# A change to a kernel

A Trainium2 kernel in Tile. Each change is traced through the code before it is run; then its result is given, and at the end why.

## The inputs

From the reference program:

~~~python
D_MODEL = 1024
BATCH = 1
SEQ = 512
DEPTH = 2
HEAD_DIM = 64
N_HEADS = D_MODEL // HEAD_DIM
SB_HEADS = N_HEADS // 2
NSA_HEADS = N_HEADS - SB_HEADS
NSA_KV_GROUPS = 2
FOX_HEADS = N_HEADS
CMP_LEN = 32
CMP_STRIDE = 16
SEL_LEN = 64
SEL_TOP = 16
WINDOW = 512
N_BRANCH = 3
Q_BLOCK = 128
ROPE_THETA = 500000.0
ROT_DIM = HEAD_DIM // 4
D_FF = 256 * ((8 * D_MODEL // 3 + 255) // 256)
CONV_WIDTH = 3
NORM_EPS = 1e-6
N_EVEN = (DEPTH + 1) // 2
N_ODD = DEPTH // 2
SB_W = SB_HEADS * HEAD_DIM
NSA_QW = NSA_HEADS * HEAD_DIM
NSA_KVW = NSA_KV_GROUPS * HEAD_DIM
EVEN_SPLITS = (SB_W, SB_W, SB_W, NSA_QW) + (NSA_KVW,) * 6 + (NSA_HEADS * N_BRANCH,)
EVEN_IN = sum(EVEN_SPLITS)
FOX_W = FOX_HEADS * HEAD_DIM
ODD_SPLITS = (FOX_W, FOX_W, FOX_W, FOX_HEADS)
ODD_IN = sum(ODD_SPLITS)
kernel_name = 'hybrid_stickbreak_nsa_fox_convffn'
_drawn_inputs = setup_inputs
def setup_inputs(seed: int = 0) -> dict:
    key = jax.random.key(seed)
    k = jax.random.split(key, 17)
    def nrm(kk, shape, scale):
        return jax.random.normal(kk, shape, jnp.float32) * scale
    d = D_MODEL
    lc = CMP_LEN * HEAD_DIM
    return {
        'x': nrm(k[0], (BATCH, SEQ, d), 1.0),
        'attn_norm': 1.0 + nrm(k[1], (DEPTH, d), 0.02),
        'ffn_norm': 1.0 + nrm(k[2], (DEPTH, d), 0.02),
        'ev_w_in': nrm(k[3], (N_EVEN, d, EVEN_IN), d ** -0.5),
        'ev_cmp_pos_k': nrm(k[4], (N_EVEN, CMP_LEN, HEAD_DIM), 0.2),
        'ev_cmp_pos_v': nrm(k[5], (N_EVEN, CMP_LEN, HEAD_DIM), 0.2),
        'ev_cmp_w_k': nrm(k[6], (N_EVEN, lc, HEAD_DIM), lc ** -0.5),
        'ev_cmp_w_v': nrm(k[7], (N_EVEN, lc, HEAD_DIM), lc ** -0.5),
        'ev_w_out': nrm(k[8], (N_EVEN, SB_W + NSA_QW, d), (SB_W + NSA_QW) ** -0.5),
        'od_w_in': nrm(k[9], (N_ODD, d, ODD_IN), d ** -0.5),
        'od_b_f': 2.0 + nrm(k[10], (N_ODD, FOX_HEADS), 0.5),
        'od_w_out': nrm(k[11], (N_ODD, FOX_W, d), FOX_W ** -0.5),
        'ffn_w_in': nrm(k[12], (DEPTH, d, 2 * D_FF), d ** -0.5),
        'ffn_conv_w': nrm(k[13], (DEPTH, CONV_WIDTH, D_FF), CONV_WIDTH ** -0.5),
        'ffn_conv_b': nrm(k[14], (DEPTH, D_FF), 0.02),
        'ffn_w_out': nrm(k[15], (DEPTH, D_FF, d), D_FF ** -0.5),
        'final_norm': 1.0 + nrm(k[16], (d,), 0.02),
    }
def setup_inputs(seed=0):
    import zlib
    import numpy as np
    out = dict(_drawn_inputs(seed))
    spreads = {}
    factors = {'attn_norm': 3.165,
     'ffn_norm': 2.782,
     'ev_cmp_pos_k': 8.0,
     'ffn_conv_b': 4.187,
     'final_norm': 2.864}
    for name, (base, spread) in spreads.items():
        noise = np.random.default_rng([zlib.crc32(name.encode()), seed]).standard_normal(out[name].shape)
        drawn = base * np.exp(spread * noise) if base else spread * noise
        out[name] = jnp.asarray(drawn.astype(out[name].dtype))
    for name, factor in factors.items():
        out[name] = (out[name] * factor).astype(out[name].dtype)
    return out
~~~

## The kernel

This version passes the check below. Parts that the changes do not touch are left out, as marked.

~~~python
from contextlib import ExitStack
import numpy as np
import concourse.bass as bass
import concourse.tile as tile
from concourse import mybir
from concourse._compat import with_exitstack
F32 = mybir.dt.float32
F32R = mybir.dt.float32r
BF = mybir.dt.bfloat16
AF = mybir.ActivationFunctionType
ALU = mybir.AluOpType
AX = mybir.AxisListType
PSUM = bass.MemoryType.PSUM
P = 128
SEQ = 512
D = 1024
NK = D // P
NF = 22
NB = SEQ // P
NEG = -1.0e30
EPS = 1e-6
POFF = ({0: 0, 1: 512, 3: 896, 2: 1024}, {2: 1280, 0: 1536, 1: 2048, 3: 2432})
TGRP = (((0, 0),), ((0, 1), (0, 3)), ((0, 2), (1, 2)), ((1, 0),), ((1, 1), (1, 3)))
EOFF = [0, 128, 384, 768]
NPERM = [0, 4, 1, 5, 2, 6, 3, 7]
CORD = [0, 1, 4, 2, 5, 3, 6, 7]
class Fill:
    def __init__(self):
        self.q = []
    def add(self, *gens):
        self.q.extend([g, False] for g in gens)
    def _start(self, n):
        for it in self.q[:n]:
            if not it[1]:
                it[1] = True
                next(it[0])
    def step(self, n):
        while n > 0 and self.q:
            self._start(2)
            try:
                if next(self.q[0][0]) == "wait":
                    return
                n -= 1
            except StopIteration:
                self.q.pop(0)
    def all(self):
        while self.q:
            self.step(1)
    def get(self, d, key):
        while key not in d:
            self.step(1)
        return d[key]
def pipeline(pairs, fill, steps):
    p1 = p2 = None
    for n, h in enumerate(list(pairs) + [None, None]):
        s = [lambda: (h.S((3,)), h.S((2,))), lambda: h.N(2), lambda: (h.S((0, 1)), h.N(0))] if h is not None else [None] * 3
        t = [lambda k=k: p1.T(k) for k in range(5)] if p1 is not None else [None] * 5
        v = p2.V if p2 is not None else None
        xs = h.extra.S if h is not None and h.extra is not None else None
        xt = p1.extra.T if p1 is not None and p1.extra is not None else None
        if h is not None and h.slow:
            seq = [s[0], t[0], "fill", t[1], "fill", s[2], v, "fill", t[2], "fill", t[3], "fill", t[4], "fill", xt]
        else:
            seq = [s[0], t[0], "fill", s[1], s[2], v, t[1], "fill", xs, t[2], "fill", t[3], "fill", t[4], "fill", xt]
        f, nf, done, m = steps(n), seq.count("fill"), 0, 0
        for a in seq:
            if a == "fill":
                m += 1
                want = f * m // nf
                fill.step(want - done)
                done = want
            elif a is not None:
                a()
        p2, p1 = p1, h
@with_exitstack
def trunk(ctx, tc, A):
    nc = tc.nc
    pe, act, dve, pool, sp = nc.tensor, nc.scalar, nc.vector, nc.gpsimd, nc.sync
    EP = ctx.enter_context
    cp = EP(tc.tile_pool(name="cp", bufs=1))
    xp = EP(tc.tile_pool(name="xp", bufs=1))
    wp = EP(tc.tile_pool(name="wp", bufs=2))
    pp = EP(tc.tile_pool(name="pp", bufs=2, space=PSUM))
    def mm(out, l, r, st, sp_):
        pe.matmul(out, l, r, start=st, stop=sp_)
    def s_banks():
        return pp.tile([P, 2, SEQ], F32, tag="s", bufs=2, name="s")
    def s_bank():
        return s_banks()[:, 0]
    def table(last=None):
        if last is None:
            return act.preload_act_table_set("natural_log_exp_and_others").ins
        with tc.issue_after(last):
            return act.preload_act_table_set("natural_log_exp_and_others").ins
    silu = []
    X, XX = [], []
    def load_x(first=False):
        X.clear()
        XX.clear()
        for c in range(0, NK, 2):
            t = xp.tile([P, 2, SEQ], F32, tag=f"x{c // 2}", name=f"x{c // 2}")
            XX.append(t)
            for h in range(2):
                (act if first and c + h in (0, 2) else sp).dma_start(t[:, h], A["x"][c + h])
                X.append(t[:, h])
    def spare(n, shape, name, dt=F32):
        return xp.tile(shape, dt, tag=f"x{n}", name=name)
    XH = [xp.tile([P, SEQ], F32R, name=f"xh{c}") for c in range(NK)]
    XL = [xp.tile([P, SEQ], F32R, name=f"xl{c}") for c in range(NK)]
    ng = cp.tile([P, 5, NK], F32, name="ng")
    rstd = cp.tile([P, SEQ], F32, name="rstd")
    rtok = cp.tile([P, NB], F32, name="rtok")
    ident = cp.tile([P, P], F32, name="ident")
    maskb = []
    mk = cp.tile([P, SEQ], F32, name="mk")
    ones = cp.tile([P, P], F32, name="ones")
    conv = cp.tile([P, 2, NF, 4], F32, name="conv")
    mask32 = wp.tile([P, 2, 2, P], F32, tag="sq", bufs=2, name="mask32")
    def load_consts(pool0):
        maskb.append(pool0.tile([P, 2, 2, P], BF, name="maskb"))
        for t, n in ((ones, "ones"), (ident, "ident"), (mask32, "mask2"), (mk, "mk"), (conv, "conv")):
            sp.dma_start(t, A[n])
        pool.tensor_copy(maskb[0], mask32)
    def warm():
        z = wp.tile([P, SEQ], BF, tag="sq", bufs=2, name="zero")
        pool.memset(z, 0.0)
        ps = pp.tile([P, SEQ], F32, tag="t", bufs=1, name="t")
        for n in range(12):
            mm(ps, z[:, 0:P], z, n == 0, n == 11)
    def weights(src, shape, alloc=None, pieces=1):
        w = wp.tile(shape, F32, tag="wraw", bufs=2, name="wraw")
        if pieces > 1:
            h = wp.tile(shape, F32R, tag="whi", bufs=2, name="whi")
            l = wp.tile(shape, F32R, tag="wlo", bufs=2, name="wlo")
            n = shape[1] // pieces
            for c in range(0, shape[1], n):
                sp.dma_start(w[:, c:c + n], src[:, c:c + n])
            return h, l, w
        sp.dma_start(w, src)
        if alloc is not None:
            h, l = alloc(shape)
        else:
            h = wp.tile(shape, F32R, tag="whi", bufs=2, name="whi")
            l = wp.tile(shape, F32R, tag="wlo", bufs=2, name="wlo")
        act.copy(h, w)
        dve.tensor_sub(l, w, h.bitcast(F32))
        return h, l
    def unit(src, use, ps=None, hl=None):
        h, l = weights(src, [P, NK, P]) if hl is None else hl
        yield
        ps = pp.tile([P, SEQ], F32, tag="mm", bufs=2, name="mm") if ps is None else ps()
        for k in range(NK):
            mm(ps, h[:, k], XH[k], k == 0, False)
            mm(ps, l[:, k], XH[k], False, False)
            mm(ps, h[:, k], XL[k], False, k == NK - 1)
            if k == NK - 1:
                use(ps)
            yield
    def vgroup(srcs, n, use, allocs=(None, None)):
        ws = [weights(s, [P, NK // 2, n], a) for s, a in zip(srcs, allocs)]
        yield
        for tb in range(NB):
            t = slice(tb * P, tb * P + P)
            ps = pp.tile([P, SEQ], F32, tag="mm", bufs=2, name="mm")
            for k in range(NK):
                h, l = ws[k // 4]
                o = ps[:, 0:n]
                mm(o, XH[k][:, t], h[:, k % 4], k == 0, False)
                mm(o, XH[k][:, t], l[:, k % 4], False, False)
                mm(o, XL[k][:, t], h[:, k % 4], False, k == NK - 1)
                if k == NK - 1:
                    use(tb, ps)
                if k % 2 == 1:
                    yield
    ACC = [None]
    def squares(c, eng=pool):
        sq = wp.tile([P, SEQ], F32, tag="sq", bufs=2, name="sq")
        act.activation(sq, X[c], AF.Square)
        if c == 0:
            ACC[0] = cp.tile([P, SEQ], F32, tag="acc", name="acc")
            eng.tensor_copy(ACC[0], sq)
        else:
            eng.tensor_add(ACC[0], ACC[0], sq)
    def feed(c, layer):
        scale_x(c, layer)
        squares(c)
    def scale_x(c, layer):
        g = ng[:, layer, c:c + 1]
        act.activation(XH[c], X[c], AF.Copy, scale=g)
        dve.scalar_tensor_tensor(XL[c], X[c], g, XH[c].bitcast(F32), op0=ALU.mult, op1=ALU.subtract)
    eps = cp.tile([P, 1], F32, name="eps")
    pool.memset(eps, EPS)
    def inv_sqrt(r, ss, n):
        t = wp.tile([P, SEQ], F32, tag="sq", bufs=2, name="rs_t")
        u = wp.tile([P, SEQ], F32, tag="sq", bufs=2, name="rs_u")
        t, u = t[:, :n], u[:, :n]
        dve.tensor_scalar(t, ss, 1.0 / D, EPS, op0=ALU.mult, op1=ALU.add)
        act.activation(u, ss, AF.Ln, bias=eps, scale=1.0 / D)
        act.activation(r, u, AF.Exp, scale=-0.5)
        dve.tensor_mul(u, r, r)
        dve.scalar_tensor_tensor(u, t, -0.5, u, op0=ALU.mult, op1=ALU.mult)
        dve.scalar_tensor_tensor(r, u, 1.5, r, op0=ALU.add, op1=ALU.mult)
    def finish(fp, src, oh, ol):
# ... lines 204 to 206 left out
        for m in ms:
            own = lambda sh: tuple(fp.tile(sh, F32R, tag=f"{t}{sh[1]}", bufs=1, name=t) for t in ("fh", "fl"))
# ... lines 209 to 212 left out
        st = s_banks()
        def products(m, b, ps, ks):
            for k in ks:
                h, l = hw[m][k]
                o, t = ps[:, 0:width[b]], parts[b]
                mm(o, h, oh[k][:, t], k == 0, False)
                mm(o, l, oh[k][:, t], False, False)
                mm(o, h, ol[k][:, t], False, k == n - 1)
        def square(m, b, ps):
            t, w = parts[b], width[b]
            added.append(dve.tensor_add(X[m][:, t], X[m][:, t], ps[:, 0:w]).ins)
            sq = fp.tile([P, SEQ], F32, tag="sq2", bufs=4, name="sq")
            act.activation(sq[:, 0:w], X[m][:, t], AF.Square)
            return sq[:, 0:w]
        def scale(b, cs):
            t = parts[b]
            for c in cs:
                if c in ms:
                    dve.scalar_tensor_tensor(X[c][:, t], X[c][:, t], ng[:, 4, c:c + 1], rstd[:, t], op0=ALU.mult, op1=ALU.mult)
                else:
                    dve.tensor_mul(X[c][:, t], X[c][:, t], rstd[:, t])
                if c % 2 == 1:
                    (act if c in (1, 5) else sp).dma_start(A["out"][c - 1:c + 1, :, t].rearrange("c p s -> p c s"), XX[c // 2][:, :, t])
        sqs = {}
        added = []
        for b in range(2):
            for m in ms:
                ps = pp.tile([P, SEQ], F32, tag="mm", bufs=2, name="mm")
# ... lines 241 to 260 left out
    def norm_stats(tok):
        st = s_banks()
        ps, ps2 = st[:, 0], st[:, 1]
        mm(ps, ones, ACC[0], True, True)
        inv_sqrt(rstd, ps, SEQ)
        if tok:
            for tb in range(NB):
                mm(ps2[:, tb:tb + 1], ACC[0][:, tb * P:tb * P + P], ones[:, 0:1], True, True)
            inv_sqrt(rtok, ps2[:, :NB], NB)
    def evac(qp, ps, scale, tag, bufs):
        f = qp.tile([P, SEQ], F32, tag=tag, bufs=bufs, name=tag)
        if scale == 1.0:
            dve.tensor_mul(f, ps, rstd)
        else:
            dve.scalar_tensor_tensor(f, ps, scale, rstd, op0=ALU.mult, op1=ALU.mult)
        return f
    def put_v(vt, h0, nh, tb, ps, c0):
        src = ps[:, c0:c0 + nh * 64].rearrange("p (h d) -> p h d", d=64)
        act.activation(vt[:, h0:h0 + nh, tb], src, AF.Copy, scale=rtok[:, tb:tb + 1])
    HALF = (slice(0, 64), slice(64, 128))
    class Pair:
        slow = False
        def __init__(self, ap, q, k, vt, vh, get_o, first, last, bias=None, gate=None, extra=None, done=None):
            self.__dict__.update(locals())
            self.started = False
        def start(self):
            if self.started:
                return
            self.started = True
            self.q, self.k = self.q(), self.k()
            if self.bias is not None:
                self.bias = self.bias()
            self.e = self.ap.tile([P, 2, 1280], F32, tag="e", bufs=2, name="e")
            self.nm = self.ap.tile([P, 2, NB], F32, tag="nm", bufs=2, name="nm")
            self.dn = self.ap.tile([P, 2, NB], F32, tag="dn", bufs=2, name="dn")
        def scores(self, ii, more):
            self.start()
            ps = s_banks()
            for i in ii:
                w = P * (i + 1)
                o = EOFF[i] - EOFF[ii[0]]
                t = slice(i * P, i * P + P)
                for hd, r in enumerate(HALF):
                    mm(ps[:, hd, o:o + w], self.q[r, t], self.k[r, 0:w], True, more is None)
                if more is not None:
                    for hd, r in enumerate(HALF):
                        more(ps[:, hd, o:o + w], r, i)
            return ps
# ... lines 309 to 320 left out
        def N(self, b):
            dn = self.dn[:, :, b:b + 2]
            dve.reciprocal(dn, dn)
            if self.gate is not None:
                dve.tensor_mul(dn, dn, self.gate[:, :, b:b + 2])
            for i in (b + 1, b):
                for hd in range(2):
                    ei = self.e[:, hd, EOFF[i]:EOFF[i] + P * (i + 1)]
                    pool.tensor_scalar(ei, ei, self.dn[:, hd, i:i + 1], 1.0, op0=ALU.mult, op1=ALU.mult)
        def T(self, n):
            if n == 0:
                self.ph = self.ap.tile([P, 2560], F32, tag="ph", bufs=2, name="ph")
            ps = pp.tile([P, SEQ], F32, tag="t", bufs=1, name="t")
            for hd, j in TGRP[n]:
                for i in range(j, NB):
                    o = POFF[hd][j] - 512 * n + (i - j) * P
                    pe.transpose(ps[:, o:o + P], self.e[:, hd, EOFF[i] + j * P:EOFF[i] + j * P + P], ident)
            act.copy(self.ph[:, 512 * n:512 * n + 512], ps)
        def V(self):
            vt, o = self.vt(), self.get_o()
            for j in (0, 1, 3, 2):
                w = SEQ - j * P
                for hd, r in enumerate(HALF):
                    p0 = POFF[hd][j]
                    mm(o[r, j * P:SEQ], vt[:, self.vh + hd, j], self.ph[:, p0:p0 + w],
                       self.first and j == 0, self.last and j == 2)
            if self.done is not None:
                self.done(o)
    class SbPair(Pair):
        slow = True
        def S(self, ii):
            def more(ps, r, i):
                for n in range(2):
                    mm(ps[:, i * P:i * P + P], maskb[0][r, 0, n], maskb[0][r, 1, n], False, n == 1)
# ... lines 355 to 358 left out
            lt = self.ap.tile([P, 2, SEQ], F32, tag="lt", bufs=2, name="lt")
# ... lines 360 to 371 left out
        def N(self, b):
            pass
    def out_pair(of, oh, ol):
        act.copy(oh, of)
        dve.tensor_sub(ol, of, oh.bitcast(F32))
    def proj(m, srcs, oh, ol, use=None, ready=None):
        n = len(oh)
        ws = [(weights(src, [P, kn, P]), kn) for src, kn in srcs]
        yield
        while ready is not None and not ready():
            yield "wait"
        ps = pp.tile([P, SEQ], F32, tag="mm", bufs=2, name="mm")
        k = 0
        for (h, l), kn in ws:
            for kk in range(kn):
                mm(ps, h[:, kk], oh[k], k == 0, False)
                mm(ps, l[:, kk], oh[k], False, False)
                mm(ps, h[:, kk], ol[k], False, k == n - 1)
                k += 1
                if k == n:
                    dve.tensor_add(X[m], X[m], ps)
                    if use is not None:
                        use(m)
                yield
    def layer0():
        with ExitStack() as es:
            qp = es.enter_context(tc.tile_pool(name="qp0", bufs=2))
            ap = es.enter_context(tc.tile_pool(name="ap0", bufs=2))
            c0 = es.enter_context(tc.tile_pool(name="c0", bufs=1))
            rc = c0.tile([P, SEQ], F32, tag="rc", name="rc")
            rs = c0.tile([P, SEQ], F32, tag="rs", name="rs")
            OH = [c0.tile([P, SEQ], F32R, name=f"oh{c}") for c in range(4)]
            OL = [c0.tile([P, SEQ], F32R, name=f"ol{c}") for c in range(4)]
            def o_tiles(c):
                c = CORD.index(c)
                if c >= 4 and c % 2 == 0:
                    t = ap.tile([P, 4, SEQ], F32R, tag="vtA" if c == 4 else "vtB", bufs=1, name=f"o{c}")
                    for d in range(2):
                        OH.append(t[:, d])
                        OL.append(t[:, 2 + d])
                return OH[c], OL[c]
            gates = c0.tile([P, NB, 24], F32, name="gates")
            gate = c0.tile([P, 3, 8, NB], F32, name="gate")
            Q, K, VT = {}, {}, {}
            def rope(f):
                s = ap.tile([P, SEQ], F32, tag="swp", bufs=1, name="swp")
                pool.memset(s, 0.0)
                for b in (0, 64):
                    sp.dma_start(s[b:b + 8], f[b + 8:b + 16])
                    sp.dma_start(s[b + 8:b + 16], f[b:b + 8])
                dve.tensor_mul(f, f, rc)
                dve.tensor_mul(s, s, rs)
                dve.tensor_add(f, f, s)
            def q_use(key, rp):
                def use(ps):
                    f = evac(qp, ps, 0.125, "q", 3)
                    if rp:
                        rope(f)
                    Q[key] = f
                return use
            def k_use(key, rp, tag="k"):
                def use(ps):
                    f = evac(qp, ps, 1.0, tag, 2 if tag == "k" else 1)
                    if rp:
                        rope(f)
                    K[key] = f
                return use
            def v_use(key):
                def use(tb, ps):
                    if tb == 0:
                        tag = "vn" if key == "n" else "vt" + "AB"[key]
                        VT["new"] = ap.tile([P, 4, NB, 64], F32, tag=tag, bufs=1, name="vt")
                    put_v(VT["new"], 0, 4, tb, ps, 0)
                    if key == "n":
                        act.activation(gates[:, tb], ps[:, 256:280], AF.Exp, scale=nrt[:, tb:tb + 1])
                    if tb == NB - 1:
                        VT[key] = VT["new"]
                        if key == "n":
                            make_gates()
                return use
            U = A["wu0"]
            v_own = (lambda sh: (ap.tile(sh, F32R, tag="vhi", bufs=1, name="vhi"), ap.tile(sh, F32R, tag="vlo", bufs=1, name="vlo")), None)
            v_sp = [lambda sh, n=n: (spare(2 * n, sh, "vhi", F32R), spare(2 * n + 1, sh, "vlo", F32R)) for n in range(2)]
            def wv(g):
                a = A[f"wv0_{g}"]
                return [a[0], a[1]]
            OF = {}
            def new_o():
                o = pp.tile([P, SEQ], F32, tag="o", bufs=1, name="o")
                return o
            def pair_done(c):
                def done(o):
                    out_pair(o, *o_tiles(c))
                    OF[c] = True
                return done
            nrt = c0.tile([P, NB], F32, name="nrt")
            cm = c0.tile([P, NB, 32], F32, name="cm")
            cv = c0.tile([P, NB], F32, name="cv")
            fl = Fill()
            h, l, w = weights(U[0], [P, NK, P], pieces=4)
            act.dma_start(ng, A["ng"])
            load_x(True)
            table()
            warm()
# ... lines 476 to 482 left out
            def early_bank():
                if not early:
                    early.append(s_banks())
                early.append(True)
                return early[0][:, len(early) - 2]
            fl.add(unit(U[0], q_use(0, False), hl=(h, l)), unit(U[4], k_use(0, False)),
                   unit(U[1], q_use(1, False), early_bank), unit(U[5], k_use(1, False), early_bank),
                   vgroup(wv(0), 256, v_use(0), v_sp))
            fl._start(2)
            load_consts(c0)
            for c in range(NK):
                squares(c, dve)
            fl.step(NK - 1)
            fl._start(3)
            norm_stats(True)
            dve.tensor_scalar(nrt, rtok, -1.0, None, op0=ALU.mult)
            sp.dma_start(rc, A["ropec"])
            sp.dma_start(rs, A["ropes"])
            sp.dma_start(cm, A["cmask"])
            sp.dma_start(cv, A["cvalid"])
            fl.all()
            T2 = {}
            def c_use(key):
                def use(ps):
                    f = evac(qp, ps, 1.0, "k", 2)
                    t2 = spare(0 if key == "k" else 3, [P, 2, SEQ], "t2")
                    for g in range(2):
                        sp.dma_start(t2[0:64, g], f[g * 64:g * 64 + 64])
                        sp.dma_start(t2[64:128, g, 0:SEQ - 1], f[g * 64:g * 64 + 64, 1:SEQ])
                    pt = c0.tile([P, 16], F32, name="pos" + key)
                    sp.dma_start(pt, A["pos" + key])
                    wc = spare(1, [P, 16, 64], "wc")
                    sp.dma_start(wc, A["wc" + key])
                    gt = spare(2, [P, 16, 2, 31], "gt")
                    for g in range(2):
                        for half in range(2):
                            v = t2[:, g, half * 16:half * 16 + 496]
                            v = v.rearrange("p (c r two) -> p r c two", r=8, two=2)[:, :, :, 0]
                            b = pt[:, half * 8:half * 8 + 8].unsqueeze(2).to_broadcast([P, 8, 31])
                            dve.tensor_add(gt[:, half * 8:half * 8 + 8, g], v, b)
                    T2[key] = (gt, wc)
                return use
            def compress(key):
                yield
                gt, wc = T2[key]
                ps2 = pp.tile([P, SEQ], F32, tag="mm", bufs=2, name="mm")
                for lp in range(16):
                    gg = gt[:, lp].rearrange("p g c -> p (g c)")
                    if key == "k":
                        mm(ps2[0:64, 0:62], wc[:, lp], gg, lp == 0, lp == 15)
                    else:
                        mm(ps2[0:62, 0:64], gg, wc[:, lp], lp == 0, lp == 15)
                if key == "k":
                    kc = c0.tile([64, 2, 31], F32, name="kc")
                    dve.tensor_copy(kc.rearrange("p g c -> p (g c)"), ps2[0:64, 0:62])
                    ks = c0.tile([64, 62], F32, name="ks")
                    pool.memset(ks, 0.0)
                    kcf = kc.rearrange("p g c -> p (g c)")
                    sp.dma_start(ks[0:8], kcf[8:16])
                    sp.dma_start(ks[8:16], kcf[0:8])
                    tab = c0.tile([64, 2, 62], F32, name="ctab")
                    sp.dma_start(tab, A["ctab"])
                    dve.tensor_mul(kcf, kcf, tab[:, 0])
                    dve.tensor_mul(ks, ks, tab[:, 1])
                    dve.tensor_add(kcf, kcf, ks)
                    bd = c0.tile([P, 2, 32], F32, name="bd")
                    pool.memset(bd, 0.0)
                    for g in range(2):
                        sp.dma_start(bd[g * 64:g * 64 + 64, g, 0:31], kc[:, g])
                    T2["bd"] = bd
                else:
                    vc = c0.tile([64, 2, 64], F32R, name="vc")
                    act.copy(vc[0:62, 0], ps2[0:62, 0:64])
                    dve.tensor_sub(vc[0:62, 1], ps2[0:62, 0:64], vc[0:62, 0].bitcast(F32))
                    vz = c0.tile([P, 2, P], F32R, name="vz")
                    pool.memset(vz.bitcast(F32), 0.0)
                    for g in range(2):
                        c = slice(64 * g, 64 * g + 64)
                        for r, b in ((g * 32, 0), (64 + g * 32, 0), (g * 32, 1)):
                            sp.dma_start(vz[r:r + 31, b, c].bitcast(F32), vc[g * 31:g * 31 + 31, b].bitcast(F32))
                    T2["vz"] = vz
                yield
            def make_gates():
                g = gates.rearrange("p t c -> p (t c)")
                dve.tensor_scalar(g, g, 1.0, None, op0=ALU.add)
                dve.reciprocal(g, g)
                dve.tensor_copy(gate.rearrange("p b h t -> p t h b"),
                                gates.rearrange("p t (h b) -> p t h b", b=3))
            class Cmp:
                def __init__(self, p):
                    self.p = p
                def S(self):
                    p = self.p
                    qf = fl.get(Q, ("n", p))
                    ps = s_bank()
                    bd = fl.get(T2, "bd").rearrange("p h c -> p (h c)")
                    for i in range(NB):
                        mm(ps[:, i * 64:i * 64 + 64], qf[:, i * P:i * P + P], bd, True, True)
                    s = ap.tile([P, NB, 2, 32], F32, tag="cs", bufs=1, name="cs")
                    m = ap.tile([P, NB, 2], F32, tag="cmx", bufs=1, name="cmx")
                    z = ps[:, 0:256].rearrange("p (t h c) -> p t h c", h=2, c=32)
                    dve.tensor_tensor(s, z, cm.unsqueeze(2).to_broadcast([P, NB, 2, 32]), op=ALU.add)
                    dve.tensor_reduce(m, s, axis=AX.X, op=ALU.max)
                    dve.tensor_tensor(s, s, m.unsqueeze(3).to_broadcast([P, NB, 2, 32]), op=ALU.subtract)
                    act.activation(s, s, AF.Exp)
                    dve.tensor_reduce(m, s, axis=AX.X, op=ALU.add)
                    dve.reciprocal(m, m)
                    dve.tensor_mul(m, m, cv.unsqueeze(2).to_broadcast([P, NB, 2]))
                    dve.tensor_mul(m, m, gate[:, 0, 2 * p:2 * p + 2].rearrange("p h t -> p t h"))
                    dve.tensor_tensor(s, s, m.unsqueeze(3).to_broadcast([P, NB, 2, 32]), op=ALU.mult)
                    self.s = s
                def T(self):
                    pt = pp.tile([P, SEQ], F32, tag="t", bufs=1, name="t")
                    for i in range(NB):
                        pe.transpose(pt[0:64, i * P:i * P + P], self.s[:, i].rearrange("p h c -> p (h c)"), ident)
                    pc = ap.tile([P, SEQ], F32R, tag="pc", bufs=1, name="pc")
                    act.copy(pc[0:64], pt[0:64])
                    dve.tensor_sub(pc[64:128], pt[0:64], pc[0:64].bitcast(F32))
                    self.pc = pc
            def nsa_pairs(p):
                box = []
                cmp = Cmp(p)
                def first_o():
                    o = new_o()
                    vz = fl.get(T2, "vz")
                    for b in range(2):
                        mm(o, vz[:, b], cmp.pc, b == 0, False)
                    box.append(o)
                    return o
                for b, key in ((1, "s"), (2, "w")):
                    yield Pair(ap, lambda: fl.get(Q, ("n", p)), lambda key=key: fl.get(K, key), lambda: fl.get(VT, "n"),
                               2 * (b - 1), first_o if b == 1 else (lambda: box[0]), False, b == 2,
                               gate=gate[:, b, 2 * p:2 * p + 2], extra=cmp if b == 1 else None,
                               done=pair_done(4 + p) if b == 2 else None)
            qk = lambda p: (unit(U[p], q_use(p, False)), unit(U[4 + p], k_use(p, False)))
            nq = lambda p: unit(U[8 + p], q_use(("n", p), True))
            sb = [SbPair(ap, lambda p=p: fl.get(Q, p), lambda p=p: fl.get(K, p), lambda p=p: fl.get(VT, p // 2),
                         2 * (p % 2), new_o, True, True, done=pair_done(p)) for p in range(4)]
            nsa = [nsa_pairs(p) for p in range(4)]
            pairs = [sb[0], sb[1], *nsa[0], sb[2], *nsa[1], sb[3], *nsa[2], *nsa[3]]
            part = lambda m: proj(m, [(A["wo0"][m][:, 0:4], 4)], OH[:4], OL[:4], ready=lambda: all(c in OF for c in CORD[:4]))
            def mid():
                load_x()
                yield
                yield
            fl.add(unit(U[12], c_use("k")), nq(0), unit(U[14], k_use("s", True, "ks")), unit(U[13], c_use("v")),
                   compress("k"), vgroup(wv(2), 280, v_use("n"), v_own), compress("v"),
                   unit(U[15], k_use("w", True, "kw")), *qk(2), nq(1), mid(), vgroup(wv(1), 256, v_use(1), v_own),
                   *qk(3), nq(2), part(0), nq(3), *[part(m) for m in range(1, NK)])
            pipeline(pairs, fl, lambda n: (30, 30, 10, 10, 10, 12, 14, 8, 6, 8, 6, 6, 7, 7)[n])
            fl.all()
            fl.add(*[proj(m, [(A["wo0"][m][:, 4:8], 4)], OH[4:], OL[4:], lambda m: feed(m, 1)) for m in range(NK)])
            fl.all()
    layer0()
    def ffn(layer, nl, final):
        with ExitStack() as es:
            fp = es.enter_context(tc.tile_pool(name=f"fp{layer}", bufs=2))
            fl = Fill()
            for half in range(2):
                GH, GL = [], []
                def pair(c):
                    cw = conv[:, layer, c]
                    box = []
                    def use_a(ps):
                        a = fp.tile([P, SEQ], F32, tag="a", bufs=2, name="a")
                        t = fp.tile([P, SEQ], F32, tag="tt", bufs=2, name="tt")
                        box.append(t)
                        dve.tensor_mul(a, ps, rstd)
                        act.activation(t, a, AF.Identity, bias=cw[:, 3:4], scale=cw[:, 2:3])
                        dve.scalar_tensor_tensor(t[:, 2:], a[:, :SEQ - 2], cw[:, 0:1], t[:, 2:], op0=ALU.mult, op1=ALU.add)
                        dve.scalar_tensor_tensor(t[:, 1:], a[:, :SEQ - 1], cw[:, 1:2], t[:, 1:], op0=ALU.mult, op1=ALU.add)
                        silu.append(act.activation(t, t, AF.Silu).ins)
                    def use_b(ps):
                        b = fp.tile([P, SEQ], F32, tag="b", bufs=2, name="b")
                        dve.tensor_mul(b, ps, rstd)
                        dve.tensor_mul(b, b, box[0])
                        gh = fp.tile([P, SEQ], F32R, tag="gh", bufs=14, name="gh")
                        gl = fp.tile([P, SEQ], F32R, tag="gl", bufs=14, name="gl")
# ... lines 661 to 667 left out
                if not half:
                    fl.step(NK - 1)
                    norm_stats(False)
                fl.all()
                if half:
                    table(silu[-1])
                src = lambda m: [(A["wfo6"][layer, m, half], 6), (A["wfo5"][layer, m, half], 5)]
                use = (final if final else lambda m: feed(m, nl)) if half else None
                if half and final:
                    fl.add(*[proj(m, src(m), GH, GL, use) for m in range(NK - 2)])
                    fl.all()
                    finish(fp, src, GH, GL)
                    return
                fl.add(*[proj(m, src(m), GH, GL, use) for m in range(NK)])
                fl.all()
    ffn(0, 2, None)
    def layer1():
        with ExitStack() as es:
            qp = es.enter_context(tc.tile_pool(name="qp1", bufs=2))
            ap = es.enter_context(tc.tile_pool(name="ap1", bufs=2))
            c1 = es.enter_context(tc.tile_pool(name="c1", bufs=1))
            OH = [c1.tile([P, SEQ], F32R, name=f"oh{c}") for c in range(NK - 1)]
            OL = [c1.tile([P, SEQ], F32R, name=f"ol{c}") for c in range(NK - 1)]
            def o_tiles(c):
                if c == NK - 1:
                    OH.append(c1.tile([P, SEQ], F32R, tag="lf", name="oh7"))
                    OL.append(c1.tile([P, SEQ], F32R, tag="uo", name="ol7"))
                return OH[c], OL[c]
            bf = c1.tile([P, 16], F32, name="bf")
            sp.dma_start(bf, A["bf"])
            dp = es.enter_context(tc.tile_pool(name="dp", bufs=1, space=bass.MemoryType.DRAM))
            cd = dp.tile([16, SEQ], F32, name="cd")
            lf = c1.tile([P, NB, 16], F32, tag="lf", name="lf")
            uo = c1.tile([P, SEQ], F32, tag="uo", name="uo")
            sp.dma_start(uo, A["uo"])
            Q, K, VT = {}, {}, {}
            U = A["wu1"]
            def q_use(key):
                def use(ps):
                    Q[key] = evac(qp, ps, 0.125, "q", 3)
                return use
            def k_use(key):
                def use(ps):
                    K[key] = evac(qp, ps, 1.0, "k", 3)
                return use
            def v_use(g):
                def use(tb, ps):
                    if tb == 0:
                        VT["new"] = ap.tile([P, 4, NB, 64], F32, tag="vt", bufs=2, name="vt")
                    vt = VT["new"]
                    if tb == NB - 1:
                        VT[g] = vt
                    if g == 0:
                        y = c1.tile([P, 16], F32, name="fy")
                        ab = c1.tile([P, 16], F32, name="fab")
                        dve.scalar_tensor_tensor(y, ps[:, 256:272], rtok[:, tb:tb + 1], bf, op0=ALU.mult, op1=ALU.add)
                        act.activation(ab, y, AF.Abs)
                        act.activation(ab, ab, AF.Exp, scale=-1.0)
                        act.activation(ab, ab, AF.Ln, bias=1.0)
                        dve.tensor_scalar(y, y, 0.0, None, op0=ALU.min)
                        dve.tensor_sub(lf[:, tb], y, ab)
                    put_v(vt, 0, 4, tb, ps, 0)
                return use
            def wv(g):
                a = A[f"wv1_{g}"]
                return [a[0], a[1]]
            def cums():
                ps = s_bank()
                for tb in range(NB):
                    mm(ps[0:16, tb * P:SEQ], lf[:, tb], uo[:, 0:SEQ - tb * P], tb == 0, tb == NB - 1)
                cs = wp.tile([16, SEQ], F32, tag="sq", bufs=2, name="csum")
                act.activation(cs, ps[0:16], AF.Copy, scale=-1.0)
                sp.dma_start(cd, cs)
            CB = {}
            def gates(p):
                cb = ap.tile([P, 2, 1280], F32, tag="cb", bufs=2, name="cb")
                for i in reversed(range(NB)):
                    w = P * (i + 1)
                    sp.dma_start(cb[:, :, EOFF[i]:EOFF[i] + w],
                                 cd[2 * p:2 * p + 2, 0:w].unsqueeze(0).to_broadcast([P, 2, w]))
                    d = cb[:, :, EOFF[i] + w - P:EOFF[i] + w]
                    pool.tensor_tensor(d, d, mk[:, 384:512].unsqueeze(1).to_broadcast([P, 2, P]), op=ALU.add)
                CB[p] = cb
            fl = Fill()
            v_l1 = lambda sh: tuple(ap.tile([P, NK // 2, 272], F32R, tag=t, bufs=1, name=t)[:, :, 0:sh[2]] for t in ("vhi", "vlo"))
# ... lines 753 to 761 left out
            OF = {}
            def new_o():
                o = pp.tile([P, SEQ], F32, tag="o", bufs=1, name="o")
                return o
            def pair_done(c):
                def done(o):
                    out_pair(o, *o_tiles(c))
                    OF[c] = True
                return done
# ... lines 771 to 777 left out
            def bias(p):
                if p < 7:
                    gates(p + 1)
                return CB.pop(p)
# ... lines 782 to 786 left out
    def last(m):
        squares(m)
        act.activation(X[m], X[m], AF.Copy, scale=ng[:, 4, m:m + 1])
    ffn(1, 4, last)
def _units(w):
    k, n = w.shape
    return np.ascontiguousarray(w.reshape(k // P, P, n // P, P).transpose(2, 1, 0, 3))
def _vg(w):
    n = w.shape[1]
    return np.ascontiguousarray(w.reshape(2, 4, P, n).transpose(0, 2, 1, 3))
def _consts():
    f = np.float32
    inv = (f(500000.0) ** (-(np.arange(8, dtype=f) * f(2.0) / f(16)))).astype(f)
    def rope(pos):
        ang = (pos.astype(f)[:, None] * inv[None, :]).astype(f)
        c, s = np.cos(ang).astype(f), np.sin(ang).astype(f)
        C = np.ones((64, len(pos)), f)
        S = np.zeros((64, len(pos)), f)
        C[0:8], C[8:16] = c.T, c.T
        S[0:8], S[8:16] = -s.T, s.T
        return C, S
    C, S = rope(np.arange(SEQ))
# ... lines 809 to 816 left out
    return dict(
# ... lines 818 to 822 left out
        ropec=np.concatenate([C, C], 0), ropes=np.concatenate([S, S], 0),
        ctab=np.ascontiguousarray(np.stack([np.concatenate([c2, c2], 1), np.concatenate([s2, s2], 1)], 1)),
        cmask=cmask, cvalid=(tok >= 31).astype(f),
    )
def layout(inp):
    i = {k: np.asarray(v) for k, v in inp.items()}
    a = _consts()
    a["x"] = i["x"][0].T.reshape(NK, P, SEQ)
    norms = [i["attn_norm"][0], i["ffn_norm"][0], i["attn_norm"][1], i["ffn_norm"][1], i["final_norm"]]
    a["ng"] = np.stack(norms).reshape(5, NK, P).transpose(2, 0, 1)
    w = i["ev_w_in"][0]
    o = np.cumsum([0, 512, 512, 512, 512] + [128] * 6 + [24])
    sq, sk, sv, nq, kc, vc, ksl, vsl, kwn, vwn, g = [w[:, o[n]:o[n + 1]] for n in range(11)]
    nq = nq.reshape(D, 8, 64)[:, NPERM].reshape(D, 512)
    g = g.reshape(D, 8, 3)[:, NPERM].reshape(D, 24)
    a["wu0"] = _units(np.concatenate([sq, sk, nq, kc, vc, ksl, kwn], 1))
    for n, v in enumerate((sv[:, :256], sv[:, 256:], np.concatenate([vsl, vwn, g], 1))):
        a[f"wv0_{n}"] = _vg(v)
    wo = i["ev_w_out"][0].reshape(16, 64, D)
    wo = wo[list(range(8)) + [8 + h for h in NPERM]].reshape(NK, P, D)
    a["wo0"] = _units(wo[CORD].reshape(D, D))
    for n, key in (("k", "ev_cmp_pos_k"), ("v", "ev_cmp_pos_v")):
        a["pos" + n] = i[key][0].reshape(16, P).T
        a["wc" + n] = i["ev_cmp_w_" + n][0].reshape(16, P, 64).transpose(1, 0, 2)
    w = i["od_w_in"][0]
    a["wu1"] = _units(w[:, :2048])
    v = w[:, 2048:3072]
    a["wv1_0"] = _vg(np.concatenate([v[:, :256], w[:, 3072:3088]], 1))
    for g in range(1, 4):
        a[f"wv1_{g}"] = _vg(v[:, g * 256:g * 256 + 256])
    a["bf"] = np.broadcast_to(i["od_b_f"][0][None, :], (P, 16))
    a["wo1"] = _units(i["od_w_out"][0])
    fi = i["ffn_w_in"].reshape(2, NK, P, 2, NF, P)
    a["wfi"] = fi.transpose(0, 4, 3, 2, 1, 5).reshape(2, 2 * NF, P, NK, P)
    fo = i["ffn_w_out"].reshape(2, 2, 11, P, NK, P).transpose(0, 4, 1, 3, 2, 5)
    a["wfo6"], a["wfo5"] = fo[:, :, :, :, :6], fo[:, :, :, :, 6:]
    cw = np.concatenate([i["ffn_conv_w"], i["ffn_conv_b"][:, None]], 1)
    a["conv"] = cw.reshape(2, 4, NF, P).transpose(3, 0, 2, 1)
    return {k: np.ascontiguousarray(v) for k, v in a.items()}
def kernel(**inputs):
# ... lines 863 to 866 left out
    A = {n: nc.dram_tensor(n, a.shape, mybir.dt.from_np(a.dtype), kind="ExternalInput").ap() for n, a in arrays.items()}
    A["out"] = nc.dram_tensor("out", (NK, P, SEQ), F32, kind="ExternalOutput").ap()
# ... lines 869 to 873 left out
~~~

## The check

Each version is built for the chip and then run in the instruction-level simulator with its race detector on. The run must end, and the outputs must be finite and agree with the reference within bounds. A version can fail by a data race, a semaphore race, a deadlock, NaN or inf, wrong values, a read of memory that it has not written, or a refusal by the build. The simulator fills memory that was never written with NaN and refuses most reads of bytes that still belong to an earlier tile. Tile gives a tile its slot at its first write; tiles of one tag take their slots in the order in which the code first writes them, while other ready work may be reordered; a deadlock over slots is found when the kernel is built.

## Change 1, to the kernel above

~~~diff
--- before.py
+++ after.py
@@ -23,7 +23,6 @@
 TGRP = (((0, 0),), ((0, 1), (0, 3)), ((0, 2), (1, 2)), ((1, 0),), ((1, 1), (1, 3)))
 EOFF = [0, 128, 384, 768]
 NPERM = [0, 4, 1, 5, 2, 6, 3, 7]
-CORD = [0, 1, 4, 2, 5, 3, 6, 7]
 class Fill:
     def __init__(self):
         self.q = []
@@ -128,10 +127,10 @@
         for n in range(12):
             mm(ps, z[:, 0:P], z, n == 0, n == 11)
     def weights(src, shape, alloc=None, pieces=1):
+        wide = lambda pool, dt, tag, bufs: pool.tile([P, shape[1], -(-shape[2] // 32) * 32], dt, tag=tag, bufs=bufs, name=tag)[:, :, 0:shape[2]]
         w = wp.tile(shape, F32, tag="wraw", bufs=2, name="wraw")
         if pieces > 1:
-            h = wp.tile(shape, F32R, tag="whi", bufs=2, name="whi")
-            l = wp.tile(shape, F32R, tag="wlo", bufs=2, name="wlo")
+            h, l = wide(wp, F32R, "whi", 2), wide(wp, F32R, "wlo", 2)
             n = shape[1] // pieces
             for c in range(0, shape[1], n):
                 sp.dma_start(w[:, c:c + n], src[:, c:c + n])
@@ -140,8 +139,7 @@
         if alloc is not None:
             h, l = alloc(shape)
         else:
-            h = wp.tile(shape, F32R, tag="whi", bufs=2, name="whi")
-            l = wp.tile(shape, F32R, tag="wlo", bufs=2, name="wlo")
+            h, l = wide(wp, F32R, "whi", 2), wide(wp, F32R, "wlo", 2)
         act.copy(h, w)
         dve.tensor_sub(l, w, h.bitcast(F32))
         return h, l
@@ -278,6 +276,7 @@
         src = ps[:, c0:c0 + nh * 64].rearrange("p (h d) -> p h d", d=64)
         act.activation(vt[:, h0:h0 + nh, tb], src, AF.Copy, scale=rtok[:, tb:tb + 1])
     HALF = (slice(0, 64), slice(64, 128))
+    SM = [None]
     class Pair:
         slow = False
         def __init__(self, ap, q, k, vt, vh, get_o, first, last, bias=None, gate=None, extra=None, done=None):
@@ -291,8 +290,8 @@
             if self.bias is not None:
                 self.bias = self.bias()
             self.e = self.ap.tile([P, 2, 1280], F32, tag="e", bufs=2, name="e")
-            self.nm = self.ap.tile([P, 2, NB], F32, tag="nm", bufs=2, name="nm")
-            self.dn = self.ap.tile([P, 2, NB], F32, tag="dn", bufs=2, name="dn")
+            self.nm = SM[0].tile([P, 2, NB], F32, tag="nm", bufs=2, name="nm")
+            self.dn = SM[0].tile([P, 2, NB], F32, tag="dn", bufs=2, name="dn")
         def scores(self, ii, more):
             self.start()
             ps = s_banks()
@@ -396,22 +395,22 @@
     def layer0():
         with ExitStack() as es:
             qp = es.enter_context(tc.tile_pool(name="qp0", bufs=2))
+            c0 = es.enter_context(tc.tile_pool(name="c0", bufs=1))
             ap = es.enter_context(tc.tile_pool(name="ap0", bufs=2))
-            c0 = es.enter_context(tc.tile_pool(name="c0", bufs=1))
+            sm = SM[0] = es.enter_context(tc.tile_pool(name="sm0", bufs=1))
             rc = c0.tile([P, SEQ], F32, tag="rc", name="rc")
             rs = c0.tile([P, SEQ], F32, tag="rs", name="rs")
             OH = [c0.tile([P, SEQ], F32R, name=f"oh{c}") for c in range(4)]
             OL = [c0.tile([P, SEQ], F32R, name=f"ol{c}") for c in range(4)]
             def o_tiles(c):
-                c = CORD.index(c)
                 if c >= 4 and c % 2 == 0:
                     t = ap.tile([P, 4, SEQ], F32R, tag="vtA" if c == 4 else "vtB", bufs=1, name=f"o{c}")
                     for d in range(2):
                         OH.append(t[:, d])
                         OL.append(t[:, 2 + d])
                 return OH[c], OL[c]
-            gates = c0.tile([P, NB, 24], F32, name="gates")
-            gate = c0.tile([P, 3, 8, NB], F32, name="gate")
+            gates = sm.tile([P, NB, 24], F32, name="gates")
+            gate = sm.tile([P, 3, 8, NB], F32, name="gate")
             Q, K, VT = {}, {}, {}
             def rope(f):
                 s = ap.tile([P, SEQ], F32, tag="swp", bufs=1, name="swp")
@@ -464,9 +463,9 @@
                     out_pair(o, *o_tiles(c))
                     OF[c] = True
                 return done
-            nrt = c0.tile([P, NB], F32, name="nrt")
-            cm = c0.tile([P, NB, 32], F32, name="cm")
-            cv = c0.tile([P, NB], F32, name="cv")
+            nrt = sm.tile([P, NB], F32, name="nrt")
+            cm = sm.tile([P, NB, 32], F32, name="cm")
+            cv = sm.tile([P, NB], F32, name="cv")
             fl = Fill()
             h, l, w = weights(U[0], [P, NK, P], pieces=4)
             act.dma_start(ng, A["ng"])
@@ -509,7 +508,7 @@
                     for g in range(2):
                         sp.dma_start(t2[0:64, g], f[g * 64:g * 64 + 64])
                         sp.dma_start(t2[64:128, g, 0:SEQ - 1], f[g * 64:g * 64 + 64, 1:SEQ])
-                    pt = c0.tile([P, 16], F32, name="pos" + key)
+                    pt = sm.tile([P, 16], F32, name="pos" + key)
                     sp.dma_start(pt, A["pos" + key])
                     wc = spare(1, [P, 16, 64], "wc")
                     sp.dma_start(wc, A["wc" + key])
@@ -533,28 +532,28 @@
                     else:
                         mm(ps2[0:62, 0:64], gg, wc[:, lp], lp == 0, lp == 15)
                 if key == "k":
-                    kc = c0.tile([64, 2, 31], F32, name="kc")
+                    kc = sm.tile([64, 2, 31], F32, name="kc")
                     dve.tensor_copy(kc.rearrange("p g c -> p (g c)"), ps2[0:64, 0:62])
-                    ks = c0.tile([64, 62], F32, name="ks")
+                    ks = sm.tile([64, 62], F32, name="ks")
                     pool.memset(ks, 0.0)
                     kcf = kc.rearrange("p g c -> p (g c)")
                     sp.dma_start(ks[0:8], kcf[8:16])
                     sp.dma_start(ks[8:16], kcf[0:8])
-                    tab = c0.tile([64, 2, 62], F32, name="ctab")
+                    tab = sm.tile([64, 2, 62], F32, name="ctab")
                     sp.dma_start(tab, A["ctab"])
                     dve.tensor_mul(kcf, kcf, tab[:, 0])
                     dve.tensor_mul(ks, ks, tab[:, 1])
                     dve.tensor_add(kcf, kcf, ks)
-                    bd = c0.tile([P, 2, 32], F32, name="bd")
+                    bd = sm.tile([P, 2, 32], F32, name="bd")
                     pool.memset(bd, 0.0)
                     for g in range(2):
                         sp.dma_start(bd[g * 64:g * 64 + 64, g, 0:31], kc[:, g])
                     T2["bd"] = bd
                 else:
-                    vc = c0.tile([64, 2, 64], F32R, name="vc")
+                    vc = sm.tile([64, 2, 64], F32R, name="vc")
                     act.copy(vc[0:62, 0], ps2[0:62, 0:64])
                     dve.tensor_sub(vc[0:62, 1], ps2[0:62, 0:64], vc[0:62, 0].bitcast(F32))
-                    vz = c0.tile([P, 2, P], F32R, name="vz")
+                    vz = sm.tile([P, 2, P], F32R, name="vz")
                     pool.memset(vz.bitcast(F32), 0.0)
                     for g in range(2):
                         c = slice(64 * g, 64 * g + 64)
@@ -578,8 +577,8 @@
                     bd = fl.get(T2, "bd").rearrange("p h c -> p (h c)")
                     for i in range(NB):
                         mm(ps[:, i * 64:i * 64 + 64], qf[:, i * P:i * P + P], bd, True, True)
-                    s = ap.tile([P, NB, 2, 32], F32, tag="cs", bufs=1, name="cs")
-                    m = ap.tile([P, NB, 2], F32, tag="cmx", bufs=1, name="cmx")
+                    s = sm.tile([P, NB, 2, 32], F32, tag="cs", bufs=1, name="cs")
+                    m = sm.tile([P, NB, 2], F32, tag="cmx", bufs=1, name="cmx")
                     z = ps[:, 0:256].rearrange("p (t h c) -> p t h c", h=2, c=32)
                     dve.tensor_tensor(s, z, cm.unsqueeze(2).to_broadcast([P, NB, 2, 32]), op=ALU.add)
                     dve.tensor_reduce(m, s, axis=AX.X, op=ALU.max)
@@ -619,17 +618,17 @@
             sb = [SbPair(ap, lambda p=p: fl.get(Q, p), lambda p=p: fl.get(K, p), lambda p=p: fl.get(VT, p // 2),
                          2 * (p % 2), new_o, True, True, done=pair_done(p)) for p in range(4)]
             nsa = [nsa_pairs(p) for p in range(4)]
-            pairs = [sb[0], sb[1], *nsa[0], sb[2], *nsa[1], sb[3], *nsa[2], *nsa[3]]
-            part = lambda m: proj(m, [(A["wo0"][m][:, 0:4], 4)], OH[:4], OL[:4], ready=lambda: all(c in OF for c in CORD[:4]))
+            pairs = sb + [h for n in nsa for h in n]
+            part = lambda m: proj(m, [(A["wo0"][m][:, 0:4], 4)], OH[:4], OL[:4], ready=lambda: 3 in OF)
             def mid():
                 load_x()
                 yield
                 yield
-            fl.add(unit(U[12], c_use("k")), nq(0), unit(U[14], k_use("s", True, "ks")), unit(U[13], c_use("v")),
-                   compress("k"), vgroup(wv(2), 280, v_use("n"), v_own), compress("v"),
-                   unit(U[15], k_use("w", True, "kw")), *qk(2), nq(1), mid(), vgroup(wv(1), 256, v_use(1), v_own),
-                   *qk(3), nq(2), part(0), nq(3), *[part(m) for m in range(1, NK)])
-            pipeline(pairs, fl, lambda n: (30, 30, 10, 10, 10, 12, 14, 8, 6, 8, 6, 6, 7, 7)[n])
+            fl.add(*qk(2), vgroup(wv(1), 256, v_use(1), v_own), *qk(3), unit(U[12], c_use("k")), nq(0),
+                   unit(U[14], k_use("s", True, "ks")), compress("k"), unit(U[13], c_use("v")),
+                   unit(U[15], k_use("w", True, "kw")), compress("v"), vgroup(wv(2), 280, v_use("n"), v_own),
+                   nq(1), mid(), part(0), part(1), nq(2), part(2), part(3), nq(3), *[part(m) for m in range(4, NK)])
+            pipeline(pairs, fl, lambda n: (20, 20, 20, 20, 12, 10, 8, 8, 8, 8, 8, 8, 8, 8)[n])
             fl.all()
             fl.add(*[proj(m, [(A["wo0"][m][:, 4:8], 4)], OH[4:], OL[4:], lambda m: feed(m, 1)) for m in range(NK)])
             fl.all()
@@ -686,6 +685,7 @@
             qp = es.enter_context(tc.tile_pool(name="qp1", bufs=2))
             ap = es.enter_context(tc.tile_pool(name="ap1", bufs=2))
             c1 = es.enter_context(tc.tile_pool(name="c1", bufs=1))
+            sm = SM[0] = es.enter_context(tc.tile_pool(name="sm1", bufs=1))
             OH = [c1.tile([P, SEQ], F32R, name=f"oh{c}") for c in range(NK - 1)]
             OL = [c1.tile([P, SEQ], F32R, name=f"ol{c}") for c in range(NK - 1)]
             def o_tiles(c):
@@ -693,7 +693,7 @@
                     OH.append(c1.tile([P, SEQ], F32R, tag="lf", name="oh7"))
                     OL.append(c1.tile([P, SEQ], F32R, tag="uo", name="ol7"))
                 return OH[c], OL[c]
-            bf = c1.tile([P, 16], F32, name="bf")
+            bf = sm.tile([P, 16], F32, name="bf")
             sp.dma_start(bf, A["bf"])
             dp = es.enter_context(tc.tile_pool(name="dp", bufs=1, space=bass.MemoryType.DRAM))
             cd = dp.tile([16, SEQ], F32, name="cd")
@@ -718,8 +718,8 @@
                     if tb == NB - 1:
                         VT[g] = vt
                     if g == 0:
-                        y = c1.tile([P, 16], F32, name="fy")
-                        ab = c1.tile([P, 16], F32, name="fab")
+                        y = sm.tile([P, 16], F32, name="fy")
+                        ab = sm.tile([P, 16], F32, name="fab")
                         dve.scalar_tensor_tensor(y, ps[:, 256:272], rtok[:, tb:tb + 1], bf, op0=ALU.mult, op1=ALU.add)
                         act.activation(ab, y, AF.Abs)
                         act.activation(ab, ab, AF.Exp, scale=-1.0)
@@ -839,8 +839,7 @@
     for n, v in enumerate((sv[:, :256], sv[:, 256:], np.concatenate([vsl, vwn, g], 1))):
         a[f"wv0_{n}"] = _vg(v)
     wo = i["ev_w_out"][0].reshape(16, 64, D)
-    wo = wo[list(range(8)) + [8 + h for h in NPERM]].reshape(NK, P, D)
-    a["wo0"] = _units(wo[CORD].reshape(D, D))
+    a["wo0"] = _units(wo[list(range(8)) + [8 + h for h in NPERM]].reshape(D, D))
     for n, key in (("k", "ev_cmp_pos_k"), ("v", "ev_cmp_pos_v")):
         a["pos" + n] = i[key][0].reshape(16, P).T
         a["wc" + n] = i["ev_cmp_w_" + n][0].reshape(16, P, 64).transpose(1, 0, 2)
~~~

### Trace

1. The hunks, in order.
 - `CORD` is deleted.
 - `weights`: a `wide` helper allocates `whi`/`wlo` with the last dimension rounded up to 32, then slices it back.
 - `SM = [None]`; `Pair.start` takes `nm`, `dn` from `SM[0]`.
 - `layer0`: `c0` is opened before `ap`; a new pool `sm0` (bufs=1); `o_tiles` drops its index mapping.
 - `gates`, `gate`, `nrt`, `cm`, `cv`, `pos*`, `kc`, `ks`, `ctab`, `bd`, `vc`, `vz`, `cs`, `cmx` move to `sm`.
 - `pairs`, `part`, the `fl.add` order and the step counts change.
 - `layer1`: pool `sm1` receives `bf`, `fy`, `fab`.
 - `layout`: `wo0` loses its `CORD` permutation.

2. `CORD` and `wo0`. Does each output chunk still meet its own weight rows? `pair_done(p)` passes c = 0..3 for the stick-breaking pairs and `pair_done(4 + p)` passes 4..7. `o_tiles(c)` returns `OH[c]`, and the weights are now in natural chunk order with NPERM applied to the second half. `part` uses rows 0:4 with `OH[:4]`, and the last projections use 4:8 with `OH[4:]`. The two agree. No printed use of `CORD` remains.

3. `o_tiles` slots. c = 4 writes a new tile of tag `vtA`, whose earlier holder VT[0] is read by sb[0].V and sb[1].V. c = 6 takes `vtB`, held by VT[1] and read by sb[2].V and sb[3].V. With all sb pairs ahead of the nsa pairs, those reads are emitted before `pair_done(4)` and `pair_done(6)`. The append at c = 4 gives OH entries 4 and 5, and at c = 6 entries 6 and 7, so the indices hold.

4. `wide`. For units the last dimension is 128, so nothing changes. For a `vgroup` of 280 or 272 the allocation is 288, sliced to `[:, :, 0:shape[2]]`. `act.copy(h, w)` and `dve.tensor_sub` write exactly the slice, and the matmuls read `h[:, k % 4]` of that slice. Pad columns are never read. At 280, growth is 4·8·4 = 128 bytes per slot. The total cannot be formed from the printed parts.

5. The `SM` pools. `SM[0]` is set at entry to `layer0` and to `layer1`, both before any `Pair.start`. `nm` and `dn` keep bufs=2, and `cs`, `cmx` keep bufs=1. Lines 309 to 320, which hold the Pair `S`, are left out; the printed `N` reads `self.dn` and `self.gate`.

6. The `fl.add` order, with steps counted per generator. `_start` consumes the first yield without counting, and a `StopIteration` is not counted either. A `unit` then gives 8 counted yields, a `vgroup` 4 × 4 = 16, `compress` 1, `mid` 1, and a `part` 4. Cumulative ends are:
 - U[2] 8, U[6] 16, `vgroup(wv(1))` 32, U[3] 40, U[7] 48.
 - U[12] 56, nq(0) 64, U[14] 72, `compress("k")` 73, U[13] 81, U[15] 89.
 - `compress("v")` 90, `vgroup(wv(2))` 106, nq(1) 114, `mid` 115.

 The pipeline budgets end at 20, 40, 60, 80, 92, 102, 110, 118 for trips n = 0..7. There are 12 pairs plus two `None`, which gives 14 trips and matches the 14 budgets.

7. The q and k slots. K2 is evacuated at step 16. In trip 0 the six fills end at 3, 6, 10, 13, 16, 20, and `s[2]` of sb[0] comes after step 6, so K0 (two `k` slots) has had all its reads emitted. Q3, at 40, takes Q0's slot after trip 0. K3 at 48 follows sb[1]'s scores. The c_use("k") tile at 56 takes K2's slot; in trip 2 sb[2]'s last scores follow 46. No reader of an old slot waits on its successor here.

8. The x slots. `c_use("k")` writes x0, x1, x2, and `compress("k")` reads x1 and x2 by step 73. `c_use("v")` then takes x3, x1, x2 at 81, and `compress("v")` reads x1 and x2 at 90. `load_x` in `mid` starts only once nq(1) is the front entry, after 106, so it follows all of these. `part(0)` asks for `3 in OF`, which is set by sb[3].V in trip 5 at the latest; the first `part` step is 116. No cycle arises.

9. Needs of trip 4, where h is nsa[0]'s branch `"s"` pair. `start` gets Q `("n", 0)` (step 64) and K `"s"` (step 72), both present. `Cmp.S` gets `bd`, set in `compress("k")` by step 73, also present. None of these gets forces a fill step.

10. Who writes `gate` before trip 4 reads it? The pair was built with `gate=gate[:, b, 2 * p:2 * p + 2]`, a plain slice with no `fl.get` behind it. The only writer is `make_gates`, with `dve.tensor_copy(gate.rearrange(...), ...)`. It is called from `v_use("n")` under `if tb == NB - 1`, at the last quarter of `vgroup(wv(2), ...)`, which is step 106.

11. The reader. `Pair.slow` is False, so trip 4's sequence is s[0], t[0], "fill", s[1], ... with five fills of a budget of 12. The first fill ends at 80 + 12·1//5 = 82. Then `h.N(2)` emits `dve.tensor_mul(dn, dn, self.gate[:, :, b:b + 2])`. At step 82 the generator in progress is U[15]; `vgroup(wv(2))` has not begun to multiply. `h.N(0)` and `Cmp.S` (`dve.tensor_mul(m, m, gate[:, 0, ...])`) follow in the same trip, also before 92. Trip 5 (up to 102) does the same for branch `"w"`.

12. Could something pull `make_gates` earlier? The only fetch of `VT["n"]` is in `Pair.V`, `self.vt()`, reached by nsa[0] in trip 6. `fl.get(T2, "vz")` in `first_o` is also trip 6. sb[2].V and sb[3].V in trips 4 and 5 fetch VT[1], complete since step 32. Nothing pulls it.

13. Can reordering repair the order? Dependencies are recorded in the order in which the code emits the accesses. A read emitted before the only write of the tile has no producer to wait for, and the later write is ordered behind that read, not before it. In the version before the change, `vgroup(wv(2))` ended at step 8+8+8+8+1+16 = 49, within budgets 30 + 30, before nsa[0] at trip 2; the new order loses that lead.

14. The `layer1` moves. `bf` is still loaded by DMA before use, and `fy`, `fab` are written by `scalar_tensor_tensor` and `Abs` before they are read. These close.

15. Forecast. The placement moves, the renumbering and the slot reuse hold. The first fault, certain on every schedule, is the nsa[0] pair's read of `gate` about 24 fill steps before its only write. `gate` is a fresh `sm` tile that owns no slot or data at that point, so the expected failure is a read of memory that was never written. The build may object first under another name, and NaN is the less likely face of the same fault.

Verdict before the run: it reads memory that it has not written, or goes out of bounds (chance of passing: 3 in 100).

### Result

The version read memory that it had not written, or went out of bounds.

~~~text
RuntimeError: Attempt to read data for sbuf tensor gate_116 (id: 42) accessed memory that's uninitialized
~~~

## Trying a fix

Steps 10 to 13 found it: `gate_116` (id 42) is the `gate` tile, read in trip 4 before `make_gates` emits its only write. Both `Pair.start` and `Cmp.S` need a fetch that drives `Fill`, like `bd`; budgets alone would leave the dependency implicit.

~~~diff
--- before.py
+++ after.py
@@ -290,4 +290,6 @@
             if self.bias is not None:
                 self.bias = self.bias()
+            if self.gate is not None:
+                self.gate = self.gate()
             self.e = self.ap.tile([P, 2, 1280], F32, tag="e", bufs=2, name="e")
             self.nm = SM[0].tile([P, 2, NB], F32, tag="nm", bufs=2, name="nm")
@@ -568,4 +570,5 @@
                 dve.tensor_copy(gate.rearrange("p b h t -> p t h b"),
                                 gates.rearrange("p t (h b) -> p t h b", b=3))
+                T2["gate"] = gate
             class Cmp:
                 def __init__(self, p):
@@ -588,5 +591,5 @@
                     dve.reciprocal(m, m)
                     dve.tensor_mul(m, m, cv.unsqueeze(2).to_broadcast([P, NB, 2]))
-                    dve.tensor_mul(m, m, gate[:, 0, 2 * p:2 * p + 2].rearrange("p h t -> p t h"))
+                    dve.tensor_mul(m, m, fl.get(T2, "gate")[:, 0, 2 * p:2 * p + 2].rearrange("p h t -> p t h"))
                     dve.tensor_tensor(s, s, m.unsqueeze(3).to_broadcast([P, NB, 2, 32]), op=ALU.mult)
                     self.s = s
@@ -612,5 +615,5 @@
                     yield Pair(ap, lambda: fl.get(Q, ("n", p)), lambda key=key: fl.get(K, key), lambda: fl.get(VT, "n"),
                                2 * (b - 1), first_o if b == 1 else (lambda: box[0]), False, b == 2,
-                               gate=gate[:, b, 2 * p:2 * p + 2], extra=cmp if b == 1 else None,
+                               gate=lambda b=b: fl.get(T2, "gate")[:, b, 2 * p:2 * p + 2], extra=cmp if b == 1 else None,
                                done=pair_done(4 + p) if b == 2 else None)
             qk = lambda p: (unit(U[p], q_use(p, False)), unit(U[4 + p], k_use(p, False)))
~~~

`start` of nsa[0] now drives the fill from step 80 to 106, so `make_gates` precedes every read. The pull stops before `part(0)`, so `get` cannot spin on "wait". The tile of `c_use("v")` is emitted after sb[3]'s scores, and `load_x` still follows `compress("v")`. No tile is added. The remaining risks are a reader of `gate` in left-out lines and a value fault that the stop hid. Chance of passing: 88 in 100.

The patched version passed the check.

The run confirms the patch: the fetch moves `make_gates` ahead of the reads, and it was not run on a chip. It cures the fault. It gives up some of the interleaving, with 26 fill steps in one burst before nsa[0]'s scores. "Both `Pair.start` and `Cmp.S` need a fetch" is false: the same pair's `start` runs first in `s[0]`. No run tested the hunks alone. Moving `vgroup(wv(2), ...)` earlier, with larger early budgets if the count needs them, is another possible place.

## Why change 1 failed

The rule comes from the code: a read emitted before the only write cannot receive its value, and a plain slice does nothing to bring the write forward. The kernel before the change had the same unguarded slice. There the write fell at step 49, inside the 60 steps spent before that pair's trip 2, so the fill count alone protected it. A chip would scale attention by leftover bytes, by the code; not run.

The trace in hindsight. The trace's forecast was right. Steps 10 and 11 decided it. The counts of steps 6, 7, 9 and 13 recompute.

Step 4 is false in "For a `vgroup` of 280 or 272 the allocation is 288": in `layer0` the first half of the 280-wide group goes through `v_own`, which allocates `sh` unrounded at 280; only the half with `None` uses `wide`. The finding does not rest on it.

Step 5 left lines 309 to 320 unseen. Step 15's doubt, "The build may object first under another name", is settled: the run stopped on the uninitialized read. No second fault showed, since the patched version passed with the placement moves, the new order and the budgets kept.

To carry over. When a change reorders filler work or its step budgets, count the step at which each tile handed over as a plain slice is written, and compare it with the step of its first emitted read. A value fetched at its use through a forcing call such as `fl.get` does not rest on that count.
